# Hybrid block: differential attention, gated linear attention, gated merge, final RMS norm

A Trainium2 kernel in Tile, and a series of changes to it. Each change is traced through the code, then its result is given.

The kernel normalizes 16 meta tokens and 1024 input rows, and holds the transposed result in SBUF as a high and a low part, `u_hi` and `u_lo`. `Stream` is a queue of projection jobs on TensorE whose steps are written between the lines of the main loops by `bg.fill`, and forced by `bg.need` or `bg.drain` before a result is read. The first phase runs four gated-linear-attention heads from pool `s2` while the stream projects queries, keys and values to DRAM. The second runs eight differential-attention heads from `s3`, with `values` of one pair of query tiles pipelined behind `softmax` of the next. The last phase multiplies both branches by gates, merges them, projects and normalizes; Tile derives all waits from tile accesses, and the slots of each tag bound how far work runs ahead.

## The inputs

The reference program's inputs, by name, type and shape:

~~~text
x: float32 [1, 1024, 1024]
meta_tokens: float32 [16, 1024]
norm_w: float32 [1, 1024]
w_in: float32 [1, 1024, 9232]
lam_q1: float32 [1, 64]
lam_k1: float32 [1, 64]
lam_q2: float32 [1, 64]
lam_k2: float32 [1, 64]
da_subln_w: float32 [1, 128]
gla_gate_w2: float32 [1, 16, 512]
gla_gate_b: float32 [1, 512]
gla_norm_w: float32 [1, 256]
w_branch_a: float32 [1, 1024, 1024]
w_branch_b: float32 [1, 1024, 1024]
w_out: float32 [1, 1024, 1024]
final_norm_w: float32 [1024]
~~~

## The kernel

This version passes the check below.

~~~python
import math
from contextlib import ExitStack
import numpy as np
import concourse.bass as bass
import concourse.tile as tile
from concourse import bass_utils, mybir
from concourse._compat import with_exitstack
F32 = mybir.dt.float32
F32R = mybir.dt.float32r
BF16 = mybir.dt.bfloat16
U8 = mybir.dt.uint8
AF = mybir.ActivationFunctionType
ALU = mybir.AluOpType
AX = mybir.AxisListType
PSUM = bass.MemoryType.PSUM
DRAM = bass.MemoryType.DRAM
P = 128
D = 1024
KC = D // P
NM = 16
S = 1024
T = NM + S
H = 8
HJ = 16
GH = 4
EPS = 1e-5
LAM_INIT = 0.8 - 0.6 * math.exp(-0.3 * 0)
LEVELS = (64, 32, 16, 8, 4, 2, 1, 0)
KP = ((0, 346), (346, 348), (694, 346))
GLA_US = (2.25, 2.25, 2.25, 2.25)
DA_US = 0.95
DA_PRE = 20.0
QP = ((NM, 512), (NM + 512, 512))
@with_exitstack
def tile_hybrid_block(
    ctx: ExitStack,
    tc: tile.TileContext,
    x,
    meta,
    norm_w,
    w_col,
    w_row,
    w_lr,
    lamv,
    subln_w,
    gate_w2,
    gate_b,
    gla_w,
    w_ba,
    w_bb,
    w_out,
    fin_w,
    c_ident,
    c_ones,
    c_maskd,
    c_masks,
    c_cos,
    c_sin,
    out,
):
    nc = tc.nc
    mm = nc.tensor.matmul
    act = nc.scalar.activation
    tt = nc.vector.tensor_tensor
    stt = nc.vector.scalar_tensor_tensor
    const = ctx.enter_context(tc.tile_pool(name="const", bufs=1))
    dram = ctx.enter_context(tc.tile_pool(name="dram", bufs=1, space=DRAM))
    uctx = ExitStack()
    upool = uctx.enter_context(tc.tile_pool(name="upool", bufs=1, side="right"))
    pproj = ctx.enter_context(tc.tile_pool(name="pproj", bufs=2, space=PSUM))
    def cload(name, src, shape):
        t = const.tile(shape, F32, name=name)
        nc.sync.dma_start(t, src)
        return t
    ident = cload("ident", c_ident, [P, P])
    nw = cload("nw", norm_w, [P, KC])
    mhalf = const.tile([P, 8], F32, name="mhalf")
    nc.gpsimd.memset(mhalf, -0.5)
    epst = const.tile([P, 1], F32, name="epst")
    nc.gpsimd.memset(epst, EPS)
    nc.scalar.preload_act_table_set("natural_log_exp_and_others")
    u_hi = upool.tile([P, KC, T], F32R, name="u_hi")
    u_lo = upool.tile([P, KC, T], F32R, name="u_lo")
    um = upool.tile([P, KC, 48], F32R, name="um")
    nc.gpsimd.memset(um.bitcast(F32), 0.0)
    d_q = dram.tile([HJ, 2, 64, S], F32, name="d_q")
    d_k = dram.tile([HJ, 2, 64, T], F32, name="d_k")
    d_v = dram.tile([H, P, 9, 2, P], F32, name="d_v")
    d_oa = dram.tile([H, 2, P, S], F32, name="d_oa")
    d_ob = dram.tile([H, 2, P, S], F32, name="d_ob")
    d_g = dram.tile([2, KC, P, S], F32, name="d_g")
    d_mb = dram.tile([KC, P, S], F32, name="d_mb")
    def rstd_small(pool, dst, ss, n, w):
        t = pool.tile([P, w], F32, name="rs_t", tag="rs_t")
        nc.vector.tensor_scalar(t, ss, 1.0 / n, EPS, ALU.mult, ALU.add)
        nc.gpsimd.tensor_tensor(dst, t, mhalf[:, :w], ALU.pow)
    def split(raw, hi, lo):
        nc.scalar.copy(hi, raw)
        tt(lo, raw, hi.bitcast(F32), ALU.subtract)
    wp = {}
    def open_w(es, name, nb):
        wp["pool"], wp["nb"] = es.enter_context(tc.tile_pool(name=name, bufs=1)), nb
    def wload(src, a):
        pool, nb = wp["pool"], wp["nb"]
        raw = pool.tile([P, KC * P], F32, name="w_raw", tag="w_raw", bufs=2)
        hi = pool.tile([P, KC * P], F32R, name="w_hi", tag="w_hi", bufs=nb)
        lo = pool.tile([P, KC * P], F32R, name="w_lo", tag="w_lo", bufs=nb)
        nc.sync.dma_start(raw, src)
        split(raw, hi, lo)
        return (hi.rearrange("p (a b) -> p a b", a=a), lo.rearrange("p (a b) -> p a b", a=a))
    def u_rhs(kc, t0, n):
        return u_hi[:, kc, t0 : t0 + n], u_lo[:, kc, t0 : t0 + n]
    def gemm_cols(w, rhs, pieces, evac):
        whi, wlo = w
        for t0, n in pieces:
            ps = pproj.tile([P, 512], F32, name="ps_proj", tag="proj")
            for kc in range(KC):
                rh, rl = rhs(kc, t0, n)
                mm(ps[:, :n], whi[:, kc], rh, start=kc == 0, stop=False)
                mm(ps[:, :n], whi[:, kc], rl, start=False, stop=False)
                mm(ps[:, :n], wlo[:, kc], rh, start=False, stop=kc == KC - 1)
                if kc == KC - 1:
                    evac(ps[:, :n], t0, n)
                yield n / 512 * 0.65
    def gemm_rows(w, evac, evac_meta):
        for ti in range(9):
            ps = pproj.tile([P, 512], F32, name="ps_proj", tag="proj")
            t0 = NM + P * (ti - 1)
            for kc in range(KC):
                hi, lo = w[kc // 4]
                hi, lo = hi[:, kc % 4], lo[:, kc % 4]
                if ti == 0:
                    mm(ps[:48, :256], um[:, kc], hi, start=kc == 0, stop=False)
                    mm(ps[:48, :256], um[:, kc], lo, start=False, stop=kc == KC - 1)
                    if kc == KC - 1:
                        evac_meta(ps)
                else:
                    uh, ul = u_hi[:, kc, t0 : t0 + P], u_lo[:, kc, t0 : t0 + P]
                    mm(ps[:, :256], uh, hi, start=kc == 0, stop=False)
                    mm(ps[:, :256], ul, hi, start=False, stop=False)
                    mm(ps[:, :256], uh, lo, start=False, stop=kc == KC - 1)
                    if kc == KC - 1:
                        evac(ps[:, :256], ti)
                yield 0.33
    class Stream:
        def __init__(self):
            self.jobs, self.gen, self.done, self.debt, self.ahead = [], None, set(), 0.0, {}
        def add(self, label, srcs, a, run):
            self.jobs.append((label, srcs, a, run))
        def soon(self, jobs):
            i = 1 if self.ahead else 0
            self.jobs[i:i] = jobs
        def _run(self):
            while self.jobs:
                label, srcs, a, run = self.jobs.pop(0)
                w = [self.ahead.pop(id(srcs), None) or wload(srcs[0], a)]
                w += [wload(x, a) for x in srcs[1:]]
                if self.jobs:
                    _, s2, a2, _ = self.jobs[0]
                    self.ahead[id(s2)] = wload(s2[0], a2)
                yield from run(w)
                self.done.add(label)
            self.gen = None
        def _step(self):
            if self.gen is None:
                if not self.jobs:
                    return None
                self.gen = self._run()
            return next(self.gen, None)
        def fill(self, us):
            self.debt += us
            while self.debt > 0:
                c = self._step()
                if c is None:
                    self.debt = 0.0
                    return
                self.debt -= c
        def need(self, label):
            while label not in self.done:
                if self._step() is None:
                    assert label in self.done, label
        def drain(self):
            while self._step() is not None:
                pass
    def cols_job(t, pieces, evac):
        return ([w_col[t]], KC, lambda w: gemm_cols(w[0], u_rhs, pieces, evac))
    def rows_job(g, evac, evac_meta):
        return ([w_row[g, 0], w_row[g, 1]], 4, lambda w: gemm_rows(w, evac, evac_meta))
    def silu(ps, dst):
        act(dst, ps, AF.Exp, scale=-1.0)
        act(dst, dst, AF.Ln, bias=1.0)
        act(dst, dst, AF.Exp, scale=-1.0)
        tt(dst, ps, dst, ALU.mult)
    with tc.tile_pool(name="s1", bufs=1) as s1, tc.tile_pool(name="p1", bufs=3, space=PSUM) as p1:
        groups = [[(meta, NM, 0)]] + [
            [(x[P * i : P * (i + 1)], P, NM + P * i) for i in range(4 * g, 4 * g + 4)] for g in range(2)
        ]
        for tiles in groups:
            xs = []
            for src, n, t0 in tiles:
                xt = s1.tile([P, D], F32, name="xt", tag="xt", bufs=9)
                nc.sync.dma_start(xt[:n], src)
                sq = s1.tile([P, D], F32, name="sq", tag="sq", bufs=2)
                ss = s1.tile([P, 1], F32, name="ss", tag="ss", bufs=4)
                act(sq[:n], xt[:n], AF.Square, accum_out=ss[:n])
                tm = s1.tile([P, 1], F32, name="tm", tag="tm", bufs=4)
                nc.vector.tensor_scalar(tm[:n], ss[:n], 1.0 / D, EPS, ALU.mult, ALU.add)
                rs = s1.tile([P, 1], F32, name="rs", tag="rs", bufs=4)
                nc.gpsimd.tensor_tensor(rs[:n], tm[:n], mhalf[:n, :1], ALU.pow)
                nc.vector.tensor_scalar(xt[:n], xt[:n], rs[:n], None, ALU.mult)
                xs.append((xt, n, t0))
            ng = sum(n for _, n, _ in xs)
            g0 = xs[0][2]
            for kc in range(KC):
                ps = p1.tile([P, 512], F32, name="ps_x", tag="x")
                o = 0
                for xt, n, t0 in xs:
                    nc.tensor.transpose(ps[:, o : o + n], xt[:n, P * kc : P * (kc + 1)], ident[:n, :n])
                    o += n
                hi, lo = u_hi[:, kc, g0 : g0 + ng], u_lo[:, kc, g0 : g0 + ng]
                act(hi, ps[:, :ng], AF.Copy, scale=nw[:, kc : kc + 1])
                stt(lo, ps[:, :ng], nw[:, kc : kc + 1], hi.bitcast(F32), ALU.mult, ALU.subtract)
            if g0 == 0:
                nc.vector.tensor_copy(um[:, :, 0:NM], u_hi[:, :, 0:NM].bitcast(F32))
                nc.vector.tensor_copy(um[:, :, 32 : 32 + NM], u_lo[:, :, 0:NM].bitcast(F32))
    ones = cload("ones", c_ones, [P, P])
    subw = cload("subw", subln_w, [P, 1])
    subw8 = const.tile([P, 1], F32, name="subw8")
    nc.vector.tensor_scalar(subw8, subw, 1.0 - LAM_INIT, None, ALU.mult)
    glaw = cload("glaw", gla_w, [P, 2])
    gateb = cload("gateb", gate_b, [P, GH])
    maskf = cload("maskf", c_maskd, [P, P])
    maskb = const.tile([P, P], BF16, name="maskb")
    nc.vector.tensor_copy(maskb, maskf)
    identb = const.tile([P, P], BF16, name="identb")
    nc.vector.tensor_copy(identb, ident)
    lams = const.tile([P, 4, 64], F32, name="lams")
    nc.sync.dma_start(lams, lamv.partition_broadcast(P))
    lprod = const.tile([P, 2, 64], F32, name="lprod")
    tt(lprod, lams[:, 0:4:2], lams[:, 1:4:2], ALU.mult)
    lsum = const.tile([P, 2], F32, name="lsum")
    nc.vector.tensor_reduce(lsum, lprod, AX.X, ALU.add)
    lexp = const.tile([P, 2], F32, name="lexp")
    act(lexp, lsum, AF.Exp)
    ldif = const.tile([P, 1], F32, name="ldif")
    tt(ldif, lexp[:, 0:1], lexp[:, 1:2], ALU.subtract)
    nlam = const.tile([P, 1], F32, name="nlam")
    nc.vector.tensor_scalar(nlam, ldif, LAM_INIT, -1.0, ALU.add, ALU.mult)
    bg = Stream()
    with ExitStack() as es:
        open_w(es, "w2", 3)
        s2c = es.enter_context(tc.tile_pool(name="s2c", bufs=1))
        w2p = s2c.tile([P, 512], F32R, name="w2p")
        glp = s2c.tile([P, T], F32R, name="glp")
        nc.gpsimd.memset(glp.bitcast(F32), 0.0)
        masks = s2c.tile([P, len(LEVELS), P], U8, name="masks")
        with tc.tile_pool(name="s2a", bufs=1) as s2a:
            lrr = s2a.tile([P, KC, NM], F32, name="lrr")
            nc.sync.dma_start(lrr, w_lr)
            lrw = s2a.tile([P, KC, 48], F32R, name="lrw")
            nc.gpsimd.memset(lrw.bitcast(F32), 0.0)
            nc.scalar.copy(lrw[:, :, 0:NM], lrr)
            tt(lrw[:, :, 32:48], lrr, lrw[:, :, 0:NM].bitcast(F32), ALU.subtract)
            w2r = s2a.tile([P, 512], F32, name="w2r")
            nc.gpsimd.memset(w2r, 0.0)
            for i in range(4):
                nc.sync.dma_start(w2r[32 * i : 32 * i + 16], gate_w2)
            nc.scalar.copy(w2p, w2r)
            w2h = s2a.tile([P, 512], F32R, name="w2h")
            nc.scalar.copy(w2h, w2r)
            tt(w2p[64:128], w2r[64:128], w2h[64:128].bitcast(F32), ALU.subtract)
            for t0, n in KP:
                ps = pproj.tile([P, 512], F32, name="ps_proj", tag="proj")
                for kc in range(KC):
                    mm(ps[:48, :n], lrw[:, kc], u_hi[:, kc, t0 : t0 + n], start=kc == 0, stop=False)
                    mm(ps[:48, :n], lrw[:, kc], u_lo[:, kc, t0 : t0 + n], start=False, stop=kc == KC - 1)
                c = slice(t0, t0 + n)
                g2 = s2a.tile([NM, 348], F32, name="g2", tag="g2", bufs=2)
                nc.scalar.copy(g2[:, :n], ps[32:48, :n])
                g1 = s2a.tile([NM, 348], F32, name="g1", tag="g1", bufs=2)
                tt(g1[:, :n], ps[0:NM, :n], g2[:, :n], ALU.add)
                nc.scalar.copy(glp[0:16, c], g1[:, :n])
                tt(glp[32:48, c], g1[:, :n], glp[0:16, c].bitcast(F32), ALU.subtract)
                nc.scalar.copy(glp[64:80, c], g1[:, :n])
                nc.vector.tensor_copy(glp[96:112, c], glp[32:48, c].bitcast(F32))
            maskr = s2a.tile([P, len(LEVELS), P], F32, name="maskr")
            nc.sync.dma_start(maskr, c_masks)
            nc.vector.tensor_copy(masks, maskr)
        s2 = es.enter_context(tc.tile_pool(name="s2", bufs=1))
        pl = es.enter_context(tc.tile_pool(name="pl", bufs=2, space=PSUM))
        pg = es.enter_context(tc.tile_pool(name="pg", bufs=1, space=PSUM))
        ats = []
        for i in range(2):
            at = s2.tile([P, 4, P], F32, name=f"at{i}")
            nc.gpsimd.memset(at, 0.0)
            ats.append(at)
        heads = {}
        def gla_proj(h):
            d = heads[h] = {"v": {}, "z": {}}
            def ev_k(ps, t0, n):
                if "k" not in d:
                    d["k"] = s2.tile([P, T], F32, name="gk", tag="gk", bufs=2)
                nc.scalar.copy(d["k"][:, t0 : t0 + n], ps)
            def ev_q(ps, t0, n):
                if "q" not in d:
                    d["q"] = s2.tile([P, S], F32, name="gq", tag="gq", bufs=2)
                act(d["q"][:, t0 - NM : t0 - NM + n], ps, AF.Copy, scale=128 ** -0.5)
            def ev_vm(ps):
                t = s2.tile([NM, 256], F32, name="vmt", tag="vmt")
                nc.scalar.copy(t, ps[32:48, :256])
                d["vm"] = s2.tile([NM, 256], F32, name="gvm", tag="gvm", bufs=2)
                tt(d["vm"], ps[:NM, :256], t, ALU.add)
            def ev_v(ps, ti):
                hf = (ti - 1) // 4
                if hf not in d["v"]:
                    d["v"][hf] = s2.tile([P, 4, 256], F32, name="gv", tag="gv", bufs=3)
                nc.scalar.copy(d["v"][hf][:, (ti - 1) % 4], ps)
            d["jobs"] = [
                (("k", h), *cols_job(20 + h, KP, ev_k)),
                (("v", h), *rows_job(4 + h, ev_v, ev_vm)),
                (("q", h), *cols_job(16 + h, QP, ev_q)),
            ]
            d["zjobs"] = []
            for vh in range(2):
                def ev_z(ps, t0, n, vh=vh):
                    z = s2.tile([P, 512], F32, name="gz", tag="gz", bufs=4)
                    silu(ps, z)
                    d["z"][vh, (t0 - NM) // 512] = z
                d["zjobs"].append((("z", h, vh), *cols_job(32 + 2 * h + vh, QP, ev_z)))
        def gla_head(h, us):
            fill = lambda w: bg.fill(us * w)
            d = heads[h]
            bg.soon(d["zjobs"])
            lg = s2.tile([P, T], F32, name="lg", tag="lg")
            for t0, n in KP:
                ps = pl.tile([P, 512], F32, name="ps_g", tag="pl")
                mm(ps[:, :n], w2p[:, P * h : P * (h + 1)], glp[:, t0 : t0 + n], start=True, stop=True)
                c = slice(t0, t0 + n)
                t = s2.tile([P, 348], F32, name="lgt", tag="lgt")
                act(t[:, :n], ps[:, :n], AF.Abs, bias=gateb[:, h : h + 1])
                act(t[:, :n], t[:, :n], AF.Exp, scale=-1.0)
                act(t[:, :n], t[:, :n], AF.Ln, bias=1.0)
                nc.vector.tensor_scalar(lg[:, c], ps[:, :n], gateb[:, h : h + 1], 0.0, ALU.add, ALU.min)
                tt(lg[:, c], lg[:, c], t[:, :n], ALU.subtract)
                fill(0.5)
            bt = lg
            for t0, n in [(0, NM)] + [(NM + P * i, P) for i in range(8)]:
                c = slice(t0, t0 + n)
                nc.vector.tensor_tensor_scan(bt[:, c], ones[:, :n], lg[:, c], 0.0, ALU.mult, ALU.add)
            bg.need(("v", h))
            gk = d["k"]
            dm = s2.tile([P, NM], F32, name="dm", tag="dm")
            tt(dm, bt[:, NM - 1 : NM].to_broadcast([P, NM]), bt[:, :NM], ALU.subtract)
            act(dm, dm, AF.Exp, scale=1.0 / 16)
            tt(dm, dm, gk[:, :NM], ALU.mult)
            pt = pg.tile([P, 4, P], F32, name="ps_t", tag="pt")
            nc.tensor.transpose(pt[:NM, 0], dm, ident)
            kmt = s2.tile([NM, P], F32, name="kmt", tag="kmt")
            nc.scalar.copy(kmt, pt[:NM, 0])
            fill(0.5)
            psd = pg.tile([P, 256], F32, name="ps_d", tag="pd")
            mm(psd, kmt, d["vm"], start=True, stop=True)
            st = s2.tile([P, 256], F32, name="st", tag="st", bufs=3)
            nc.scalar.copy(st, psd)
            fill(0.5)
            bg.need(("q", h))
            gq = d["q"]
            for half in range(2):
                c0 = NM + 512 * half
                bh = bt[:, c0 : c0 + 512]
                kh = gk[:, c0 : c0 + 512]
                qh = gq[:, 512 * half : 512 * (half + 1)]
                gv = d["v"][half]
                at = ats[half]
                eb = s2.tile([P, 512], F32, name="eb", tag="eb", bufs=2)
                act(eb, bh, AF.Exp, scale=1.0 / 16)
                qe = s2.tile([P, 512], F32, name="qe", tag="qe")
                tt(qe, qh, eb, ALU.mult)
                kd = s2.tile([P, 512], F32, name="kd", tag="kd")
                b3 = bh.rearrange("p (n c) -> p n c", c=P)
                nc.gpsimd.tensor_tensor(
                    kd.rearrange("p (n c) -> p n c", c=P),
                    b3[:, :, P - 1 : P].to_broadcast([P, 4, P]),
                    b3,
                    ALU.subtract,
                )
                act(kd, kd, AF.Exp, scale=1.0 / 16)
                tt(kd, kd, kh, ALU.mult)
                def level_x(li):
                    s = LEVELS[li]
                    if not s:
                        return None
                    xl = s2.tile([P, 512], F32, name="xl", tag="xl", bufs=3)
                    x3, l3, k3, q3 = (
                        v.rearrange("p (n c) -> p n c", c=2 * s) for v in (xl, bh, kh, qh)
                    )
                    ref = l3[:, :, s - 1 : s].to_broadcast([P, 256 // s, s])
                    nc.gpsimd.tensor_tensor(x3[:, :, :s], ref, l3[:, :, :s], ALU.subtract)
                    nc.gpsimd.tensor_tensor(x3[:, :, s:], l3[:, :, s:], ref, ALU.subtract)
                    act(xl, xl, AF.Exp, scale=1.0 / 16)
                    tt(x3[:, :, :s], x3[:, :, :s], k3[:, :, :s], ALU.mult)
                    tt(x3[:, :, s:], x3[:, :, s:], q3[:, :, s:], ALU.mult)
                    return xl
                xs = {0: level_x(0)}
                fill(1)
                pt = pg.tile([P, 4, P], F32, name="ps_t", tag="pt")
                for n in range(4):
                    nc.tensor.transpose(pt[:, n], kd[:, P * n : P * (n + 1)], ident)
                kt = s2.tile([P, 4, P], F32, name="kt", tag="kt")
                nc.scalar.copy(kt, pt)
                fill(1)
                for li in range(len(LEVELS)):
                    if li + 1 < len(LEVELS):
                        xs[li + 1] = level_x(li + 1)
                    fill(1)
                    ps = pl.tile([P, 4, P], F32, name="ps_l", tag="pl")
                    xl = xs.pop(li)
                    for n in range(4):
                        c = slice(P * n, P * (n + 1))
                        a, b = (kh, qh) if xl is None else (xl, xl)
                        mm(ps[:, n], a[:, c], b[:, c], start=True, stop=True)
                    nc.vector.copy_predicated(at, masks[:, li : li + 1].to_broadcast([P, 4, P]), ps)
                    fill(1)
                oc = s2.tile([P, 4, 256], F32, name="oc", tag="oc")
                ss = s2.tile([P, 4], F32, name="sso", tag="sso", bufs=2)
                for n in range(4):
                    if n % 2 == 0:
                        po = pg.tile([P, 2, 256], F32, name="ps_o", tag="po")
                    o = po[:, n % 2]
                    mm(o, qe[:, P * n : P * (n + 1)], st, start=True, stop=False)
                    mm(o, at[:, n], gv[:, n], start=False, stop=True)
                    nc.scalar.copy(oc[:, n], o)
                    sqo = s2.tile([P, 256], F32, name="sqo", tag="sqo")
                    act(sqo, o, AF.Square, accum_out=ss[:, n : n + 1])
                    if 4 * half + n < 7:
                        psd = pg.tile([P, 256], F32, name="ps_d", tag="pd")
                        mm(psd, kt[:, n], gv[:, n], start=True, stop=True)
                        st2 = s2.tile([P, 256], F32, name="st", tag="st", bufs=3)
                        stt(st2, st, eb[:, P * n + P - 1 : P * n + P], psd, ALU.mult, ALU.add)
                        st = st2
                    fill(1)
                ro = s2.tile([P, 4], F32, name="ro", tag="ro", bufs=2)
                rstd_small(s2, ro, ss, 256, 4)
                for n in range(4):
                    nc.vector.tensor_scalar(oc[:, n], oc[:, n], ro[:, n : n + 1], None, ALU.mult)
                bg.need(("z", h, 1))
                fill(1)
                for vh in range(2):
                    pt = pg.tile([P, 4, P], F32, name="ps_t", tag="pt")
                    for n in range(4):
                        nc.tensor.transpose(pt[:, n], oc[:, n, P * vh : P * (vh + 1)], ident)
                    ob = s2.tile([P, 512], F32, name="ob", tag="ob")
                    stt(
                        ob, pt.rearrange("p n c -> p (n c)"), glaw[:, vh : vh + 1], d["z"][vh, half], ALU.mult, ALU.mult
                    )
                    store_split(s2, ob, d_ob[2 * h + vh, :, :, 512 * half : 512 * (half + 1)])
                    fill(1)
                if half == 0 and h + 1 < GH:
                    bg.soon(heads[h + 1]["jobs"])
        def store_split(pool, src, dst):
            n = src.shape[-1]
            st = pool.tile([P, 2, 512], F32R, name="qks", tag="qks", bufs=2)
            split(src, st[:, 0, :n], st[:, 1, :n])
            for e in range(2):
                nc.sync.dma_start(dst[e], st[:, e, :n].bitcast(F32))
        def da_qk(base, dst, pieces, lo_t):
            def put(i, raw, t0, n):
                st = s2.tile([P, 2, 512], F32R, name="qks", tag="qks", bufs=2)
                split(raw, st[:, 0, :n], st[:, 1, :n])
                for e in range(2):
                    nc.sync.dma_start(
                        dst[:, e, 8 * i : 8 * i + 8, t0 - lo_t : t0 - lo_t + n], st[:, e, :n].bitcast(F32)
                    )
            def rope(a, b, t0, n):
                cs = s2.tile([P, 512], F32, name="cs", tag="cs")
                nc.sync.dma_start(cs[:, :n], c_cos[:, t0 : t0 + n])
                sn = s2.tile([P, 512], F32, name="sn", tag="sn")
                nc.sync.dma_start(sn[:, :n], c_sin[:, t0 : t0 + n])
                for i, (u, v, op) in enumerate(((a, b, ALU.subtract), (b, a, ALU.add))):
                    t1 = s2.tile([P, 512], F32, name="rt1", tag="rt1")
                    t2 = s2.tile([P, 512], F32, name="rt2", tag="rt2")
                    tt(t1[:, :n], u[:, :n], cs[:, :n], ALU.mult)
                    tt(t2[:, :n], v[:, :n], sn[:, :n], ALU.mult)
                    tt(t1[:, :n], t1[:, :n], t2[:, :n], op)
                    put(i, t1[:, :n], t0, n)
            def run_rope(w):
                for piece in pieces:
                    ab = []
                    def ev(ps, t0, n):
                        r = s2.tile([P, 512], F32, name="rraw", tag="rraw", bufs=2)
                        nc.scalar.copy(r[:, :n], ps)
                        ab.append(r)
                    for i in range(2):
                        yield from gemm_cols(w[i], u_rhs, (piece,), ev)
                    rope(*ab, *piece)
            bg.add(("qk", base, 0), [w_col[base], w_col[base + 1]], KC, run_rope)
            for i in range(2, 8):
                bg.add(
                    ("qk", base, i), *cols_job(base + i, pieces, lambda ps, t0, n, i=i: put(i, ps, t0, n))
                )
        def da_v(g):
            def flush(vs, n, ti):
                for hh in range(2):
                    nc.sync.dma_start(d_v[2 * g + hh, :n, ti], vs[:n, :, P * hh : P * (hh + 1)].bitcast(F32))
            def evm(ps):
                t = s2.tile([NM, 256], F32, name="vmt", tag="vmt")
                nc.scalar.copy(t, ps[32:48, :256])
                t2 = s2.tile([NM, 256], F32, name="vmt2", tag="vmt2")
                tt(t2, ps[:NM, :256], t, ALU.add)
                vs = s2.tile([P, 2, 256], F32R, name="vs", tag="qks", bufs=2)
                split(t2, vs[:NM, 0], vs[:NM, 1])
                flush(vs, NM, 0)
            def ev(ps, ti):
                vs = s2.tile([P, 2, 256], F32R, name="vs", tag="qks", bufs=2)
                split(ps, vs[:, 0], vs[:, 1])
                flush(vs, P, ti)
            bg.add(("da_v", g), *rows_job(g, ev, evm))
        for h in range(GH):
            gla_proj(h)
        bg.soon(heads[0]["jobs"])
        da_qk(8, d_k, KP, 0)
        da_qk(0, d_q, QP, NM)
        for g in range(4):
            da_v(g)
        bg.need(("k", 0))
        for h in range(GH):
            gla_head(h, GLA_US[h])
        bg.drain()
    n_early = 10
    gates = [(br, i) for br in (1, 0) for i in range(KC)]
    def gate_job(pool, br, i):
        def ev(ps, t0, n):
            t = pool.tile([P, 512], F32, name="gst", tag="gst", bufs=2)
            nc.scalar.copy(t, ps)
            nc.sync.dma_start(d_g[br, i, :, t0 - NM : t0 - NM + n], t)
        bg.add(("g", br, i), *cols_job(40 + 8 * br + i, QP, ev))
    last_exp = []
    with ExitStack() as es:
        open_w(es, "w3", 2)
        s3 = es.enter_context(tc.tile_pool(name="s3", bufs=1))
        psS = es.enter_context(tc.tile_pool(name="psS", bufs=2, space=PSUM))
        psT = es.enter_context(tc.tile_pool(name="psT", bufs=1, space=PSUM))
        psV = es.enter_context(tc.tile_pool(name="psV", bufs=1, space=PSUM))
        za, vts = {}, {}
        def za_job(h):
            def ev(ps, t0, n):
                z = s3.tile([P, 512], F32, name="za", tag="za", bufs=4)
                silu(ps, z)
                za[h, (t0 - NM) // 512] = z
            bg.add(("za", h), *cols_job(24 + h, QP, ev))
        gi = 0
        for h in range(H):
            za_job(h)
            while gi < n_early and gi < (h + 1) * n_early / H:
                gate_job(s3, *gates[gi])
                gi += 1
        QK = {}
        def load_head(h):
            vt = s3.tile([P, 9, 2, P], F32R, name="vt", tag="vt", bufs=2)
            nc.gpsimd.dma_start(vt[:NM, 0].bitcast(F32), d_v[h, :NM, 0])
            nc.gpsimd.dma_start(vt[:, 1:].bitcast(F32), d_v[h, :, 1:])
            vts[h] = vt
            for j in range(2):
                hj = 2 * h + j
                kk = s3.tile([P, T], F32R, name="kk", tag="kk", bufs=3)
                nc.gpsimd.dma_start(kk.bitcast(F32), d_k[hj].rearrange("e d t -> (e d) t"))
                qh = s3.tile([P, S], F32R, name="qh", tag="qh", bufs=3)
                ql = s3.tile([P, S], F32R, name="ql", tag="ql", bufs=3)
                for e in range(2):
                    nc.gpsimd.dma_start(qh[64 * e : 64 * e + 64].bitcast(F32), d_q[hj, 0])
                    nc.gpsimd.dma_start(ql[64 * e : 64 * e + 64].bitcast(F32), d_q[hj, 1])
                QK[h, j] = (qh, ql, kk)
        def softmax(h, qt):
            nk = NM + P * (qt + 1)
            qc = slice(P * qt, P * (qt + 1))
            m = s3.tile([P, 2], F32, name="m", tag="m", bufs=2)
            sm = s3.tile([P, 2], F32, name="sm", tag="sm", bufs=2)
            big = nk > 1024
            if big:
                ms = psT.tile([P, 512], F32, name="ps_m", tag="t")
                m2 = s3.tile([P, 2], F32, name="m2", tag="m2", bufs=2)
                sm2 = s3.tile([P, 2], F32, name="sm2", tag="sm2", bufs=2)
            scores = []
            for j in range(2):
                qh, ql, kk = QK[h, j]
                sc = psS.tile([P, 2, 512], F32, name="ps_s", tag="s")
                extra = None
                if nk <= 512:
                    pieces = [(0, nk, sc[:, 0, :nk])]
                    main = (0, nk, sc[:, 0, :nk])
                elif not big:
                    hn = nk // 2
                    pieces = [(0, hn, sc[:, 0, :hn]), (hn, hn, sc[:, 1, :hn])]
                    main = (0, nk, sc[:, :, :hn])
                else:
                    extra = ms[:, NM * j : NM * (j + 1)]
                    pieces = [(NM, 512, sc[:, 0]), (NM + 512, 512, sc[:, 1]), (0, NM, extra)]
                    main = (NM, 1024, sc[:, :, :])
                diag = nk - P
                for k0, n, ps in pieces:
                    has = k0 <= diag < k0 + n
                    mm(ps, qh[:, qc], kk[:, k0 : k0 + n], start=True, stop=False)
                    mm(ps, ql[:, qc], kk[:, k0 : k0 + n], start=False, stop=not has)
                    if has:
                        mm(ps[:, diag - k0 : diag - k0 + P], identb, maskb, start=False, stop=True)
                ax = AX.XY if len(main[2].shape) == 3 else AX.X
                nc.vector.tensor_reduce(m[:, j : j + 1], main[2], ax, ALU.max)
                scores.append((main, extra))
            if big:
                nc.vector.tensor_reduce(m2, ms[:, : 2 * NM].rearrange("p (j n) -> p j n", j=2), AX.X, ALU.max)
                tt(m, m, m2, ALU.max)
            nm = s3.tile([P, 2], F32, name="nm", tag="nm", bufs=2)
            nc.vector.tensor_scalar(nm, m, -0.125, None, ALU.mult)
            pj = []
            for j in range(2):
                (k0, n, ps), extra = scores[j]
                pt = s3.tile([P, T], F32, name=f"p{j}", tag=f"p{j}", bufs=4 if j == 0 else 2)
                dst = pt[:, k0 : k0 + n]
                if len(ps.shape) == 3:
                    dst = dst.rearrange("p (a b) -> p a b", a=2)
                b = nm[:, j : j + 1]
                act(dst, ps, AF.Exp, bias=b, scale=0.125, accum_out=sm[:, j : j + 1])
                if big:
                    act(pt[:, :NM], extra, AF.Exp, bias=b, scale=0.125, accum_out=sm2[:, j : j + 1])
                pj.append(pt)
            if big:
                tt(sm, sm, sm2, ALU.add)
            r = s3.tile([P, 2], F32, name="r", tag="r", bufs=2)
            nc.vector.reciprocal(r, sm)
            c2 = s3.tile([P, 1], F32, name="c2", tag="c2", bufs=2)
            tt(c2, r[:, 1:2], nlam, ALU.mult)
            p1, p2 = pj
            nc.vector.tensor_scalar(p2[:, :nk], p2[:, :nk], c2, None, ALU.mult)
            stt(p1[:, :nk], p1[:, :nk], r[:, 0:1], p2[:, :nk], ALU.mult, ALU.add)
            return p1
        def values(h, pq, ptiles):
            vt = vts[h]
            pv = psV.tile([P, 512], F32, name="ps_v", tag="pv")
            for qi in range(2):
                nc.tensor.transpose(pv[:NM, 256 + P * qi : 256 + P * (qi + 1)], ptiles[qi][:, :NM], ident)
            pm = s3.tile([NM, 2, 256], F32R, name="pm", tag="pm")
            split(pv[:NM, 256:512], pm[:, 0], pm[:, 1])
            def av(dst, vh, vl, th, tl, first, last):
                mm(dst, vh, th, start=first, stop=False)
                mm(dst, vh, tl, start=False, stop=False)
                mm(dst, vl, th, start=False, stop=last)
            for b in range(pq + 1):
                tp = psT.tile([P, 512], F32, name="ps_t", tag="t")
                blocks = []
                o = 0
                for kb in (2 * b, 2 * b + 1):
                    o0 = o
                    for qi in range(2):
                        if kb > 2 * pq + qi:
                            continue
                        nc.tensor.transpose(tp[:, o : o + P], ptiles[qi][:, NM + P * kb : NM + P * (kb + 1)], ident)
                        o += P
                    blocks.append((kb, o0, o - o0))
                th = s3.tile([P, 512], F32R, name="th", tag="th", bufs=2)
                tl = s3.tile([P, 512], F32R, name="tl", tag="tl", bufs=2)
                split(tp[:, :o], th[:, :o], tl[:, :o])
                yield
                if b == 0:
                    av(pv[:, :256], vt[:NM, 0, 0], vt[:NM, 0, 1], pm[:, 0], pm[:, 1], True, False)
                for kb, o0, n in blocks:
                    c = slice(o0, o0 + n)
                    last = b == pq and kb == 2 * b + 1
                    av(pv[:, 256 - n : 256], vt[:, 1 + kb, 0], vt[:, 1 + kb, 1], th[:, c], tl[:, c], False, last)
            osq = s3.tile([P, 256], F32, name="osq", tag="osq", bufs=2)
            act(osq, pv[:, :256], AF.Square)
            yield
            mm(pv[:, 256:512], ones, osq, start=True, stop=True)
            act(osq, pv[:, 256:512], AF.Ln, scale=1.0 / P, bias=epst)
            last_exp.append(act(osq, osq, AF.Exp, scale=-0.5))
            oa = s3.tile([P, 256], F32, name="oa", tag="oa")
            stt(oa, pv[:, :256], subw8, osq, ALU.mult, ALU.mult)
            bg.need(("za", h))
            tt(oa, oa, za[h, pq // 2][:, 256 * (pq % 2) : 256 * (pq % 2) + 256], ALU.mult)
            st = s3.tile([P, 2, 256], F32R, name="oas", tag="oas", bufs=2)
            split(oa, st[:, 0], st[:, 1])
            nc.sync.dma_start(
                d_oa[h, :, :, 256 * pq : 256 * (pq + 1)].rearrange("e p t -> p e t"), st.bitcast(F32)
            )
        fill = lambda w: bg.fill(DA_US * w)
        def steps(gen, n):
            for _ in range(n):
                if next(gen, 0) == 0:
                    return
                fill(1)
        prev = iter(())
        load_head(0)
        bg.fill(DA_PRE)
        for h in range(H):
            for pq in range(4):
                pts = []
                n = (pq if pq else 4) + 1
                for qi in range(2):
                    pts.append(softmax(h, 2 * pq + qi))
                    if pq == 0 and qi == 1 and h + 1 < H:
                        load_head(h + 1)
                    fill(1)
                    steps(prev, n // 2 if qi == 0 else n + 1)
                prev = values(h, pq, pts)
        steps(prev, 99)
        bg.drain()
    last_exp = last_exp[-1]
    with ExitStack() as es:
        open_w(es, "w4", 2)
        s4 = es.enter_context(tc.tile_pool(name="s4", bufs=1))
        s4a = es.enter_context(tc.tile_pool(name="s4a", bufs=16))
        po = es.enter_context(tc.tile_pool(name="po", bufs=2, space=PSUM))
        def pair(pool, name):
            return (
                pool.tile([P, S], F32R, name=name + "h", tag="big"),
                pool.tile([P, S], F32R, name=name + "l", tag="big"),
            )
        def oload(pool, src):
            hl = pair(pool, "o")
            for e in range(2):
                nc.gpsimd.dma_start(hl[e].bitcast(F32), src[e])
            return hl
        for br, i in gates[n_early:]:
            gate_job(s4, br, i)
        bg.fill(1)
        ob = [oload(s4a, d_ob[k]) for k in range(KC)]
        bg.drain()
        uctx.close()
        s4b = es.enter_context(tc.tile_pool(name="s4b", bufs=20))
        oa = [oload(s4b, d_oa[k]) for k in range(KC)]
        def wo_load(k):
            hl = pair(s4b, "wo")
            raw = wp["pool"].tile([P, KC * P], F32, name="w_raw", tag="w_raw", bufs=2)
            nc.sync.dma_start(raw, w_out[P * k : P * (k + 1)])
            split(raw, *hl)
            return hl
        wo = [wo_load(k) for k in range(2)]
        merged = []
        Q2 = ((0, 512), (512, 512))
        def branch(br, i, src, mg):
            def ev(ps, t0, n):
                c = slice(t0, t0 + n)
                g = s4.tile([P, 512], F32, name="gl", tag="gl", bufs=2)
                nc.sync.dma_start(g, d_g[br, i, :, c])
                act(g, g, AF.Sigmoid)
                tt(g, ps, g, ALU.mult)
                if br:
                    nc.sync.dma_start(d_mb[i, :, c], g)
                else:
                    m = s4.tile([P, 512], F32, name="ml", tag="ml", bufs=2)
                    nc.sync.dma_start(m, d_mb[i, :, c])
                    tt(g, g, m, ALU.add)
                    split(g, mg[0][:, c], mg[1][:, c])
            rhs = lambda kc, t0, n: (src[kc][0][:, t0 : t0 + n], src[kc][1][:, t0 : t0 + n])
            bg.add(("y", br, i), [(w_bb if br else w_ba)[i]], KC, lambda w: gemm_cols(w[0], rhs, Q2, ev))
        with tc.issue_after(last_exp.ins):
            for i in range(KC):
                branch(1, i, ob, None)
            bg.drain()
            for i in range(KC):
                mg = pair(s4a, "mg")
                branch(0, i, oa, mg)
                merged.append(mg)
            bg.drain()
        wo += [wo_load(k) for k in range(2, KC)]
        fw = []
        for nh in range(2):
            f = s4.tile([P, 512], F32, name="fw", tag="fw", bufs=2)
            nc.sync.dma_start(f, fin_w[512 * nh : 512 * (nh + 1)].partition_broadcast(P))
            fw.append(f)
        for ti in range(8):
            rows = slice(P * ti, P * (ti + 1))
            xr = []
            ss = s4.tile([P, 2], F32, name="fss", tag="fss", bufs=2)
            for nh, tag in enumerate(("xa", "xb")):
                c = slice(512 * nh, 512 * (nh + 1))
                xt = s4.tile([P, 512], F32, name="xr", tag=tag, bufs=2)
                nc.sync.dma_start(xt, x[rows, c])
                ps = po.tile([P, 512], F32, name="ps_out", tag="o")
                for k in range(KC):
                    mh, ml = merged[k][0][:, rows], merged[k][1][:, rows]
                    mm(ps, mh, wo[k][0][:, c], start=k == 0, stop=False)
                    mm(ps, ml, wo[k][0][:, c], start=False, stop=False)
                    mm(ps, mh, wo[k][1][:, c], start=False, stop=k == KC - 1)
                tt(xt, ps, xt, ALU.add)
                sq = s4.tile([P, 512], F32, name="fsq", tag="fsq")
                act(sq, xt, AF.Square, accum_out=ss[:, nh : nh + 1])
                xr.append(xt)
            st = s4.tile([P, 1], F32, name="fst", tag="fst", bufs=2)
            tt(st, ss[:, 0:1], ss[:, 1:2], ALU.add)
            rs = s4.tile([P, 1], F32, name="frs", tag="frs", bufs=2)
            rstd_small(s4, rs, st, D, 1)
            for nh in range(2):
                nc.vector.scalar_tensor_tensor(xr[nh], xr[nh], rs, fw[nh], ALU.mult, ALU.mult)
                nc.sync.dma_start(out[rows, 512 * nh : 512 * (nh + 1)], xr[nh])
_OUT = (S, D)
def _consts():
    f = np.float32
    c = {}
    c["c_ident"] = np.eye(P, dtype=f)
    c["c_ones"] = np.ones((P, P), f)
    q, k = np.arange(P)[:, None], np.arange(P)[None, :]
    c["c_maskd"] = np.where(k <= q, 0.0, -1e30).astype(f)
    m = np.zeros((P, len(LEVELS), P), f)
    j, t = np.arange(P)[:, None], np.arange(P)[None, :]
    for i, s in enumerate(LEVELS):
        if s:
            m[:, i] = (j // (2 * s) == t // (2 * s)) & (j % (2 * s) < s) & (t % (2 * s) >= s)
        else:
            m[:, i] = j == t
    c["c_masks"] = m
    half = 8
    inv = (np.float64(500000.0) ** (-np.arange(half, dtype=np.float64) / half)).astype(f)
    ang = np.arange(T, dtype=f)[None, :] * inv[:, None]
    c["c_cos"] = np.tile(np.cos(ang.astype(np.float64)).astype(f), (HJ, 1))
    c["c_sin"] = np.tile(np.sin(ang.astype(np.float64)).astype(f), (HJ, 1))
    return c
def _layout(i):
    a = {k: np.asarray(v) for k, v in i.items()}
    w = a["w_in"][0]
    o = np.cumsum([0, 1024, 1024, 1024, 1024, 512, 512, 1024, 1024, 16, 1024, 1024])
    aq, ak, av, az, gq, gk, gv, gz, glr, ga, gb = (w[:, o[n] : o[n + 1]] for n in range(11))
    hj = lambda m: m.reshape(D, HJ, 8, 8).transpose(0, 2, 1, 3).reshape(D, 1024)
    cols = lambda m: m.reshape(KC, P, -1, P).transpose(2, 1, 0, 3)
    wc = np.concatenate([hj(aq), hj(ak), gq, gk, az, gz, ga, gb], axis=1)
    wr = np.concatenate([av, gv], axis=1)
    r = {
        "x": a["x"][0],
        "meta": a["meta_tokens"],
        "norm_w": a["norm_w"][0].reshape(KC, P).T,
        "w_col": cols(wc).reshape(-1, P, KC * P),
        "w_row": wr.reshape(2, 4, P, 8, 256).transpose(3, 0, 2, 1, 4).reshape(8, 2, P, 1024),
        "w_lr": glr.reshape(KC, P, NM).transpose(1, 0, 2),
        "lamv": np.concatenate([a["lam_q1"], a["lam_k1"], a["lam_q2"], a["lam_k2"]], axis=0),
        "subln_w": a["da_subln_w"].reshape(P, 1),
        "gate_w2": a["gla_gate_w2"][0],
        "gate_b": a["gla_gate_b"][0].reshape(GH, P).T,
        "gla_w": a["gla_norm_w"][0].reshape(2, P).T,
        "w_ba": cols(a["w_branch_a"][0]).reshape(KC, P, KC * P),
        "w_bb": cols(a["w_branch_b"][0]).reshape(KC, P, KC * P),
        "w_out": a["w_out"][0],
        "fin_w": a["final_norm_w"],
    }
    r.update(_consts())
    return r
def kernel(**inputs):
    import concourse.bacc as _bacc
    import concourse.tile as _tile
    from concourse.bass_utils import run_bass_kernel_spmd as _run
    nc = _bacc.Bacc("TRN2", target_bir_lowering=False, num_devices=1)
    arrays, args = {}, []
    for name, a in _layout(inputs).items():
        a = np.ascontiguousarray(a)
        arrays[f"in_{name}_dram"] = a
        args.append(nc.dram_tensor(f"in_{name}_dram", a.shape, mybir.dt.from_np(a.dtype), kind="ExternalInput").ap())
    args.append(nc.dram_tensor("out_0_dram", _OUT, F32, kind="ExternalOutput").ap())
    with _tile.TileContext(nc) as tc:
        tile_hybrid_block(tc, *args)
    r = _run(nc, [arrays], core_ids=[0])
    return r.results[0]["out_0_dram"].reshape(1, S, D)
~~~

## The check

Each version is built for the chip and then run in the instruction-level simulator with its race detector on. The run must end, and the outputs must be finite and agree with the reference within bounds. A version can fail by a data race (a PSUM bank conflict among them), a semaphore race, a deadlock, NaN or inf, wrong values, a read of memory that it has not written, or a refusal by the build. The simulator fills memory that was never written with NaN and refuses most reads of bytes that still belong to an earlier tile. Tile gives a tile its slot at its first write; tiles of one tag take their slots in the order in which the code first writes them, while other ready work may be reordered; a deadlock over slots is found when the kernel is built.

## Change 1, to the kernel above

~~~diff
--- before.py
+++ after.py
@@ -27,9 +27,8 @@
 LAM_INIT = 0.8 - 0.6 * math.exp(-0.3 * 0)
 LEVELS = (64, 32, 16, 8, 4, 2, 1, 0)
 KP = ((0, 346), (346, 348), (694, 346))
-GLA_US = (2.25, 2.25, 2.25, 2.25)
-DA_US = 0.95
-DA_PRE = 20.0
+GLA_US = (3.4, 3.4, 3.4, 3.4)
+DA_US = 1.1
 QP = ((NM, 512), (NM + 512, 512))
 @with_exitstack
 def tile_hybrid_block(
@@ -507,11 +506,11 @@
                 nc.scalar.copy(t, ps[32:48, :256])
                 t2 = s2.tile([NM, 256], F32, name="vmt2", tag="vmt2")
                 tt(t2, ps[:NM, :256], t, ALU.add)
-                vs = s2.tile([P, 2, 256], F32R, name="vs", tag="qks", bufs=2)
+                vs = s2.tile([P, 2, 256], F32R, name="vs", tag="vs", bufs=2)
                 split(t2, vs[:NM, 0], vs[:NM, 1])
                 flush(vs, NM, 0)
             def ev(ps, ti):
-                vs = s2.tile([P, 2, 256], F32R, name="vs", tag="qks", bufs=2)
+                vs = s2.tile([P, 2, 256], F32R, name="vs", tag="vs", bufs=2)
                 split(ps, vs[:, 0], vs[:, 1])
                 flush(vs, P, ti)
             bg.add(("da_v", g), *rows_job(g, ev, evm))
@@ -526,7 +525,7 @@
         for h in range(GH):
             gla_head(h, GLA_US[h])
         bg.drain()
-    n_early = 10
+    n_early = 12
     gates = [(br, i) for br in (1, 0) for i in range(KC)]
     def gate_job(pool, br, i):
         def ev(ps, t0, n):
@@ -534,7 +533,7 @@
             nc.scalar.copy(t, ps)
             nc.sync.dma_start(d_g[br, i, :, t0 - NM : t0 - NM + n], t)
         bg.add(("g", br, i), *cols_job(40 + 8 * br + i, QP, ev))
-    last_exp = []
+    last_exp = None
     with ExitStack() as es:
         open_w(es, "w3", 2)
         s3 = es.enter_context(tc.tile_pool(name="s3", bufs=1))
@@ -570,7 +569,7 @@
                     nc.gpsimd.dma_start(qh[64 * e : 64 * e + 64].bitcast(F32), d_q[hj, 0])
                     nc.gpsimd.dma_start(ql[64 * e : 64 * e + 64].bitcast(F32), d_q[hj, 1])
                 QK[h, j] = (qh, ql, kk)
-        def softmax(h, qt):
+        def softmax(h, qt, fill):
             nk = NM + P * (qt + 1)
             qc = slice(P * qt, P * (qt + 1))
             m = s3.tile([P, 2], F32, name="m", tag="m", bufs=2)
@@ -633,7 +632,7 @@
             nc.vector.tensor_scalar(p2[:, :nk], p2[:, :nk], c2, None, ALU.mult)
             stt(p1[:, :nk], p1[:, :nk], r[:, 0:1], p2[:, :nk], ALU.mult, ALU.add)
             return p1
-        def values(h, pq, ptiles):
+        def values(h, pq, ptiles, fill):
             vt = vts[h]
             pv = psV.tile([P, 512], F32, name="ps_v", tag="pv")
             for qi in range(2):
@@ -659,7 +658,7 @@
                 th = s3.tile([P, 512], F32R, name="th", tag="th", bufs=2)
                 tl = s3.tile([P, 512], F32R, name="tl", tag="tl", bufs=2)
                 split(tp[:, :o], th[:, :o], tl[:, :o])
-                yield
+                fill(1)
                 if b == 0:
                     av(pv[:, :256], vt[:NM, 0, 0], vt[:NM, 0, 1], pm[:, 0], pm[:, 1], True, False)
                 for kb, o0, n in blocks:
@@ -668,10 +667,10 @@
                     av(pv[:, 256 - n : 256], vt[:, 1 + kb, 0], vt[:, 1 + kb, 1], th[:, c], tl[:, c], False, last)
             osq = s3.tile([P, 256], F32, name="osq", tag="osq", bufs=2)
             act(osq, pv[:, :256], AF.Square)
-            yield
+            fill(1)
             mm(pv[:, 256:512], ones, osq, start=True, stop=True)
             act(osq, pv[:, 256:512], AF.Ln, scale=1.0 / P, bias=epst)
-            last_exp.append(act(osq, osq, AF.Exp, scale=-0.5))
+            last = act(osq, osq, AF.Exp, scale=-0.5)
             oa = s3.tile([P, 256], F32, name="oa", tag="oa")
             stt(oa, pv[:, :256], subw8, osq, ALU.mult, ALU.mult)
             bg.need(("za", h))
@@ -681,29 +680,21 @@
             nc.sync.dma_start(
                 d_oa[h, :, :, 256 * pq : 256 * (pq + 1)].rearrange("e p t -> p e t"), st.bitcast(F32)
             )
+            return last
         fill = lambda w: bg.fill(DA_US * w)
-        def steps(gen, n):
-            for _ in range(n):
-                if next(gen, 0) == 0:
-                    return
-                fill(1)
-        prev = iter(())
-        load_head(0)
-        bg.fill(DA_PRE)
+        prev = None
         for h in range(H):
+            load_head(h)
             for pq in range(4):
                 pts = []
-                n = (pq if pq else 4) + 1
                 for qi in range(2):
-                    pts.append(softmax(h, 2 * pq + qi))
-                    if pq == 0 and qi == 1 and h + 1 < H:
-                        load_head(h + 1)
+                    pts.append(softmax(h, 2 * pq + qi, fill))
                     fill(1)
-                    steps(prev, n // 2 if qi == 0 else n + 1)
-                prev = values(h, pq, pts)
-        steps(prev, 99)
+                if prev is not None:
+                    values(*prev, fill)
+                prev = (h, pq, pts, )
+        last_exp = values(*prev, fill)
         bg.drain()
-    last_exp = last_exp[-1]
     with ExitStack() as es:
         open_w(es, "w4", 2)
         s4 = es.enter_context(tc.tile_pool(name="s4", bufs=1))
@@ -717,12 +708,11 @@
         def oload(pool, src):
             hl = pair(pool, "o")
             for e in range(2):
-                nc.gpsimd.dma_start(hl[e].bitcast(F32), src[e])
+                nc.sync.dma_start(hl[e].bitcast(F32), src[e])
             return hl
+        ob = [oload(s4a, d_ob[k]) for k in range(KC)]
         for br, i in gates[n_early:]:
             gate_job(s4, br, i)
-        bg.fill(1)
-        ob = [oload(s4a, d_ob[k]) for k in range(KC)]
         bg.drain()
         uctx.close()
         s4b = es.enter_context(tc.tile_pool(name="s4b", bufs=20))
~~~

The change raises `GLA_US` and `DA_US`, gives `vs` its own tag, sets `n_early` to 12, makes `values` a plain function run after both softmaxes, moves `load_head(h)` to each head's start and loads `ob` earlier on `nc.sync`. Two things are to be checked: whether the `s2` phase fits SBUF with the added `vs` slots, and whether `load_head(h)` leaves the pending `values` its `vt`.

Each tile takes its bytes per partition, rounded up to 32. While `s2` is open, `const` holds 3,936 B, `upool` 68,096 B, `w2` with three slots of `w_hi` and `w_lo` 32,768 B, and `s2c` 7,232 B, together 112,032 B. The Trainium skill's page "SBUF — State Buffer" leaves about 208 KiB, or about 212,800 B, after the descriptor scratch, so `s2` can have at most about 100,800 B.

With `vs` inside `qks`, the tags of `s2` come to 98,592 B: `gv` 12,288, `gk` 8,320, `gq`, `gz` and `qks` 8,192 each, `xl` 6,144, the rest 47,264. The new `tag="vs", bufs=2` adds two slots of 2 × 256 × 4 = 2,048 B. The pool then asks for 102,688 B, about 1,900 B more than remains, and the build cannot place `s2`.

`vt` has two slots. At `load_head(h)` the pending call is `(h-1, 3)`, which reads `vts[h-1]`; the new tile takes head h-2's slot, whose last `values` is already written. That place holds, but `s2` has no room.

Verdict: the build refuses it.

Result: the version was refused by the build.

~~~text
ValueError: Not enough space for pool "s2" with 100.28125 kb per partition, max_allocated=0 in MemoryType.SB. There was 98.4375 kb per partition left
  Pool allocated at kernel.py:288
  line 847, in kernel: tile_hybrid_block(tc, *args)
~~~

## Change 2, to the kernel above

~~~diff
--- before.py
+++ after.py
@@ -526,7 +526,7 @@
         for h in range(GH):
             gla_head(h, GLA_US[h])
         bg.drain()
-    n_early = 10
+    n_early = 12
     gates = [(br, i) for br in (1, 0) for i in range(KC)]
     def gate_job(pool, br, i):
         def ev(ps, t0, n):
@@ -534,7 +534,7 @@
             nc.scalar.copy(t, ps)
             nc.sync.dma_start(d_g[br, i, :, t0 - NM : t0 - NM + n], t)
         bg.add(("g", br, i), *cols_job(40 + 8 * br + i, QP, ev))
-    last_exp = []
+    last_exp = None
     with ExitStack() as es:
         open_w(es, "w3", 2)
         s3 = es.enter_context(tc.tile_pool(name="s3", bufs=1))
@@ -570,7 +570,7 @@
                     nc.gpsimd.dma_start(qh[64 * e : 64 * e + 64].bitcast(F32), d_q[hj, 0])
                     nc.gpsimd.dma_start(ql[64 * e : 64 * e + 64].bitcast(F32), d_q[hj, 1])
                 QK[h, j] = (qh, ql, kk)
-        def softmax(h, qt):
+        def softmax(h, qt, fill):
             nk = NM + P * (qt + 1)
             qc = slice(P * qt, P * (qt + 1))
             m = s3.tile([P, 2], F32, name="m", tag="m", bufs=2)
@@ -633,7 +633,7 @@
             nc.vector.tensor_scalar(p2[:, :nk], p2[:, :nk], c2, None, ALU.mult)
             stt(p1[:, :nk], p1[:, :nk], r[:, 0:1], p2[:, :nk], ALU.mult, ALU.add)
             return p1
-        def values(h, pq, ptiles):
+        def values(h, pq, ptiles, fill):
             vt = vts[h]
             pv = psV.tile([P, 512], F32, name="ps_v", tag="pv")
             for qi in range(2):
@@ -659,7 +659,7 @@
                 th = s3.tile([P, 512], F32R, name="th", tag="th", bufs=2)
                 tl = s3.tile([P, 512], F32R, name="tl", tag="tl", bufs=2)
                 split(tp[:, :o], th[:, :o], tl[:, :o])
-                yield
+                fill(1)
                 if b == 0:
                     av(pv[:, :256], vt[:NM, 0, 0], vt[:NM, 0, 1], pm[:, 0], pm[:, 1], True, False)
                 for kb, o0, n in blocks:
@@ -668,10 +668,10 @@
                     av(pv[:, 256 - n : 256], vt[:, 1 + kb, 0], vt[:, 1 + kb, 1], th[:, c], tl[:, c], False, last)
             osq = s3.tile([P, 256], F32, name="osq", tag="osq", bufs=2)
             act(osq, pv[:, :256], AF.Square)
-            yield
+            fill(1)
             mm(pv[:, 256:512], ones, osq, start=True, stop=True)
             act(osq, pv[:, 256:512], AF.Ln, scale=1.0 / P, bias=epst)
-            last_exp.append(act(osq, osq, AF.Exp, scale=-0.5))
+            last = act(osq, osq, AF.Exp, scale=-0.5)
             oa = s3.tile([P, 256], F32, name="oa", tag="oa")
             stt(oa, pv[:, :256], subw8, osq, ALU.mult, ALU.mult)
             bg.need(("za", h))
@@ -681,29 +681,21 @@
             nc.sync.dma_start(
                 d_oa[h, :, :, 256 * pq : 256 * (pq + 1)].rearrange("e p t -> p e t"), st.bitcast(F32)
             )
+            return last
         fill = lambda w: bg.fill(DA_US * w)
-        def steps(gen, n):
-            for _ in range(n):
-                if next(gen, 0) == 0:
-                    return
-                fill(1)
-        prev = iter(())
-        load_head(0)
-        bg.fill(DA_PRE)
+        prev = None
         for h in range(H):
+            load_head(h)
             for pq in range(4):
                 pts = []
-                n = (pq if pq else 4) + 1
                 for qi in range(2):
-                    pts.append(softmax(h, 2 * pq + qi))
-                    if pq == 0 and qi == 1 and h + 1 < H:
-                        load_head(h + 1)
+                    pts.append(softmax(h, 2 * pq + qi, fill))
                     fill(1)
-                    steps(prev, n // 2 if qi == 0 else n + 1)
-                prev = values(h, pq, pts)
-        steps(prev, 99)
+                if prev is not None:
+                    values(*prev, fill)
+                prev = (h, pq, pts, )
+        last_exp = values(*prev, fill)
         bg.drain()
-    last_exp = last_exp[-1]
     with ExitStack() as es:
         open_w(es, "w4", 2)
         s4 = es.enter_context(tc.tile_pool(name="s4", bufs=1))
@@ -717,12 +709,11 @@
         def oload(pool, src):
             hl = pair(pool, "o")
             for e in range(2):
-                nc.gpsimd.dma_start(hl[e].bitcast(F32), src[e])
+                nc.sync.dma_start(hl[e].bitcast(F32), src[e])
             return hl
+        ob = [oload(s4a, d_ob[k]) for k in range(KC)]
         for br, i in gates[n_early:]:
             gate_job(s4, br, i)
-        bg.fill(1)
-        ob = [oload(s4a, d_ob[k]) for k in range(KC)]
         bg.drain()
         uctx.close()
         s4b = es.enter_context(tc.tile_pool(name="s4b", bufs=20))
~~~

The change turns `values` from a generator into a function called after both softmaxes, loads each head at its own start, drops the `DA_PRE` fill, sets `n_early` to 12 and issues the `ob` loads earlier on `nc.sync`. Two things are to be checked: whether the pending `values` keeps its `vt` and `p0` tiles until read, and whether the `ob` loads can wait on `nc.sync` without blocking work they depend on.

`load_head(h)` stands where `prev` is `(h-1, 3, pts)`. `vt` has `bufs=2`, so tile h takes the slot of tile h-2, whose last reader, `values` for `(h-2, 3)`, was written after the first two softmaxes of head h-1. `p0` has four slots and a pair of query tiles uses two. When one pair writes its two, the pair before it is pending and the pair before that has already had its `values`. `kk`, `qh` and `ql` have three slots; head h replaces tiles that only softmaxes of earlier heads read. The pending tiles stay whole.

The eight `oload` calls write 16 `big` tiles and `s4a` has 16 slots. They wait on the `d_ob` stores of the first phase and on the users of the `w3` and `s3` bytes, all written above, no later than by the attention phase's `bg.drain()`. Their first reader is `branch(1, ...)`. The four gate jobs queued behind them on `nc.sync` use `u_hi`, `u_lo`, `w4` and `gst`, and no `ob` load waits on any of these four. `uctx.close()` still follows the drain, so no circle forms.

Verdict: it passes the check.

Result: the version passed the check.

## Change 3, on top of change 2

~~~diff
--- before.py
+++ after.py
@@ -27,9 +27,8 @@
 LAM_INIT = 0.8 - 0.6 * math.exp(-0.3 * 0)
 LEVELS = (64, 32, 16, 8, 4, 2, 1, 0)
 KP = ((0, 346), (346, 348), (694, 346))
-GLA_US = (2.25, 2.25, 2.25, 2.25)
-DA_US = 0.95
-DA_PRE = 20.0
+GLA_US = (3.4, 3.4, 3.4, 3.4)
+DA_US = 1.1
 QP = ((NM, 512), (NM + 512, 512))
 @with_exitstack
 def tile_hybrid_block(
~~~

The change raises the background fill rates `GLA_US` and `DA_US` and deletes the constant `DA_PRE`. Two things are to be checked: whether the `qks`, `gz`, `gv` and `za` slots can still be released in the order in which the faster stream first writes their tiles, and whether no remaining line reads `DA_PRE`.

The rates decide only at which lines `fill` writes stream steps. `put`, `store_split` and the `ev` and `evm` of `da_v` each fill a `qks` tile and issue its stores with no `yield` between, so earlier tiles' readers stand above the next first write. `gz` has four slots for a head's four tiles, and `bg.soon(d["zjobs"])` opens `gla_head(h)`, below every read of head h-1. `gv` has three slots; the next head's jobs enter after half 0 of head h, so the tiles displaced are half 1 of head h-1 and half 0 of head h, both read above. For these tags code order is a feasible schedule at any rate.

`za` has four slots and two tiles a head. Head h+2's tile may be written first and wait on `values` of head h. The stream takes slots of `w_raw`, `w_hi`, `w_lo`, `proj`, `gst` and `za`; attention takes none of these and needs from the stream only `za[h]`, so it advances and frees the slot.

The version it starts from has no `bg.fill(DA_PRE)`; the surviving reads are `GLA_US[h]` and `DA_US * w`.

Verdict: it passes the check.

Result: the version passed the check.

## Change 4, to the kernel above

~~~diff
--- before.py
+++ after.py
@@ -86,8 +86,8 @@
     d_q = dram.tile([HJ, 2, 64, S], F32, name="d_q")
     d_k = dram.tile([HJ, 2, 64, T], F32, name="d_k")
     d_v = dram.tile([H, P, 9, 2, P], F32, name="d_v")
-    d_oa = dram.tile([H, 2, P, S], F32, name="d_oa")
-    d_ob = dram.tile([H, 2, P, S], F32, name="d_ob")
+    d_oa = dram.tile([H, P, S], F32, name="d_oa")
+    d_ob = dram.tile([H, P, S], F32, name="d_ob")
     d_g = dram.tile([2, KC, P, S], F32, name="d_g")
     d_mb = dram.tile([KC, P, S], F32, name="d_mb")
     def rstd_small(pool, dst, ss, n, w):
@@ -449,20 +449,14 @@
                     pt = pg.tile([P, 4, P], F32, name="ps_t", tag="pt")
                     for n in range(4):
                         nc.tensor.transpose(pt[:, n], oc[:, n, P * vh : P * (vh + 1)], ident)
-                    ob = s2.tile([P, 512], F32, name="ob", tag="ob")
+                    ob = s2.tile([P, 512], F32, name="ob", tag="ob", bufs=2)
                     stt(
                         ob, pt.rearrange("p n c -> p (n c)"), glaw[:, vh : vh + 1], d["z"][vh, half], ALU.mult, ALU.mult
                     )
-                    store_split(s2, ob, d_ob[2 * h + vh, :, :, 512 * half : 512 * (half + 1)])
+                    nc.sync.dma_start(d_ob[2 * h + vh, :, 512 * half : 512 * (half + 1)], ob)
                     fill(1)
                 if half == 0 and h + 1 < GH:
                     bg.soon(heads[h + 1]["jobs"])
-        def store_split(pool, src, dst):
-            n = src.shape[-1]
-            st = pool.tile([P, 2, 512], F32R, name="qks", tag="qks", bufs=2)
-            split(src, st[:, 0, :n], st[:, 1, :n])
-            for e in range(2):
-                nc.sync.dma_start(dst[e], st[:, e, :n].bitcast(F32))
         def da_qk(base, dst, pieces, lo_t):
             def put(i, raw, t0, n):
                 st = s2.tile([P, 2, 512], F32R, name="qks", tag="qks", bufs=2)
@@ -528,15 +522,16 @@
         bg.drain()
     n_early = 10
     gates = [(br, i) for br in (1, 0) for i in range(KC)]
-    def gate_job(pool, br, i):
+    def gate_job(br, i):
         def ev(ps, t0, n):
-            t = pool.tile([P, 512], F32, name="gst", tag="gst", bufs=2)
+            t = gpool.tile([P, 512], F32, name="gst", tag="gst", bufs=2)
             nc.scalar.copy(t, ps)
             nc.sync.dma_start(d_g[br, i, :, t0 - NM : t0 - NM + n], t)
         bg.add(("g", br, i), *cols_job(40 + 8 * br + i, QP, ev))
     last_exp = []
+    open_w(ctx, "w3", 2)
+    gpool = ctx.enter_context(tc.tile_pool(name="gpool", bufs=1))
     with ExitStack() as es:
-        open_w(es, "w3", 2)
         s3 = es.enter_context(tc.tile_pool(name="s3", bufs=1))
         psS = es.enter_context(tc.tile_pool(name="psS", bufs=2, space=PSUM))
         psT = es.enter_context(tc.tile_pool(name="psT", bufs=1, space=PSUM))
@@ -552,8 +547,10 @@
         for h in range(H):
             za_job(h)
             while gi < n_early and gi < (h + 1) * n_early / H:
-                gate_job(s3, *gates[gi])
+                gate_job(*gates[gi])
                 gi += 1
+        for g in gates[n_early:]:
+            gate_job(*g)
         QK = {}
         def load_head(h):
             vt = s3.tile([P, 9, 2, P], F32R, name="vt", tag="vt", bufs=2)
@@ -672,15 +669,11 @@
             mm(pv[:, 256:512], ones, osq, start=True, stop=True)
             act(osq, pv[:, 256:512], AF.Ln, scale=1.0 / P, bias=epst)
             last_exp.append(act(osq, osq, AF.Exp, scale=-0.5))
-            oa = s3.tile([P, 256], F32, name="oa", tag="oa")
+            oa = s3.tile([P, 256], F32, name="oa", tag="oa", bufs=2)
             stt(oa, pv[:, :256], subw8, osq, ALU.mult, ALU.mult)
             bg.need(("za", h))
             tt(oa, oa, za[h, pq // 2][:, 256 * (pq % 2) : 256 * (pq % 2) + 256], ALU.mult)
-            st = s3.tile([P, 2, 256], F32R, name="oas", tag="oas", bufs=2)
-            split(oa, st[:, 0], st[:, 1])
-            nc.sync.dma_start(
-                d_oa[h, :, :, 256 * pq : 256 * (pq + 1)].rearrange("e p t -> p e t"), st.bitcast(F32)
-            )
+            nc.sync.dma_start(d_oa[h, :, 256 * pq : 256 * (pq + 1)], oa)
         fill = lambda w: bg.fill(DA_US * w)
         def steps(gen, n):
             for _ in range(n):
@@ -702,10 +695,8 @@
                     steps(prev, n // 2 if qi == 0 else n + 1)
                 prev = values(h, pq, pts)
         steps(prev, 99)
-        bg.drain()
     last_exp = last_exp[-1]
     with ExitStack() as es:
-        open_w(es, "w4", 2)
         s4 = es.enter_context(tc.tile_pool(name="s4", bufs=1))
         s4a = es.enter_context(tc.tile_pool(name="s4a", bufs=16))
         po = es.enter_context(tc.tile_pool(name="po", bufs=2, space=PSUM))
@@ -716,24 +707,21 @@
             )
         def oload(pool, src):
             hl = pair(pool, "o")
-            for e in range(2):
-                nc.gpsimd.dma_start(hl[e].bitcast(F32), src[e])
+            raw = s4.tile([P, S], F32, name="oraw", tag="oraw", bufs=2)
+            nc.sync.dma_start(raw, src)
+            split(raw, *hl)
             return hl
-        for br, i in gates[n_early:]:
-            gate_job(s4, br, i)
-        bg.fill(1)
         ob = [oload(s4a, d_ob[k]) for k in range(KC)]
         bg.drain()
         uctx.close()
         s4b = es.enter_context(tc.tile_pool(name="s4b", bufs=20))
-        oa = [oload(s4b, d_oa[k]) for k in range(KC)]
+        oa = []
         def wo_load(k):
             hl = pair(s4b, "wo")
             raw = wp["pool"].tile([P, KC * P], F32, name="w_raw", tag="w_raw", bufs=2)
             nc.sync.dma_start(raw, w_out[P * k : P * (k + 1)])
             split(raw, *hl)
             return hl
-        wo = [wo_load(k) for k in range(2)]
         merged = []
         Q2 = ((0, 512), (512, 512))
         def branch(br, i, src, mg):
@@ -755,6 +743,10 @@
         with tc.issue_after(last_exp.ins):
             for i in range(KC):
                 branch(1, i, ob, None)
+            for k in range(KC):
+                bg.fill(10.4)
+                oa.append(oload(s4b, d_oa[k]))
+            wo = [wo_load(k) for k in range(2)]
             bg.drain()
             for i in range(KC):
                 mg = pair(s4a, "mg")
~~~

The change stores `d_oa` and `d_ob` unsplit and splits them on load, keeps `w3` and a new `gpool` open to the end, queues all gates in the attention phase without its final drain, and loads `oa` between branch fills. Two things are to be checked: whether jobs left in `bg` use only open pools, and whether `w3`, `gpool`, `s4`, `s4a` and `s4b` fit SBUF together.

Jobs run in queue order: `za_job(7)` is followed by one early gate and the six of `gates[n_early:]`. `values` calls `bg.need(("za", h))`, and `steps(prev, 99)` exhausts `values` for `(7, 3)` inside the `with` that owns `s3`. All `za` jobs are therefore done when `s3` closes, and only gate jobs can remain. They use `w3` and `gpool`, both entered on `ctx`, `pproj`, and `u_hi` and `u_lo`, which `uctx.close()` frees after `bg.drain()`. Every pool they touch is open.

Per partition, `const` has 3,936 B, `upool` 68,096, `w3` 24,576, `gpool` 4,096, `s4` with `oraw` 30,944 and `s4a` 65,536: 197,184 of about 212,800 B. After `uctx.close()`, `s4b` with 81,920 B replaces `upool`: 211,008 B. Attention totals 204,128 B with its `s3` of 103,424, and the second `ob` slot brings the first phase to 212,672 B. All fit.

The stores match `[H, P, S]`, `oload` splits each row block itself, and 16 `oa` plus four `wo` tiles fill the 20 slots of `s4b` exactly.

Verdict: it passes the check.

Result: the version passed the check.

## Change 5, on top of change 3

~~~diff
--- before.py
+++ after.py
@@ -723,7 +723,6 @@
             nc.sync.dma_start(raw, w_out[P * k : P * (k + 1)])
             split(raw, *hl)
             return hl
-        wo = [wo_load(k) for k in range(2)]
         merged = []
         Q2 = ((0, 512), (512, 512))
         def branch(br, i, src, mg):
@@ -745,6 +744,10 @@
         with tc.issue_after(last_exp.ins):
             for i in range(KC):
                 branch(1, i, ob, None)
+            for k in range(KC):
+                bg.fill(10.4)
+                oa.append(oload(s4b, d_oa[k]))
+            wo = [wo_load(k) for k in range(2)]
             bg.drain()
             for i in range(KC):
                 mg = pair(s4a, "mg")
~~~

The change moves the loading of the first two `wo` pairs into the `issue_after` block and adds there a loop that calls `bg.fill(10.4)` and appends an `oload` of each `d_oa[k]` to `oa`. Two things are to be checked: whether every `big` tile of `s4b` gets one of the 20 slots without waiting on a later reader, and whether `oa[0]` to `oa[7]` stay intact until `branch(0, ...)` reads them.

The line `oa = [oload(s4b, d_oa[k]) for k in range(KC)]` still stands above the block, so 16 `big` tiles hold 16 of the 20 slots. The loop appends eight more pairs, `oa[8]` to `oa[15]`. `rhs` indexes `src[kc]` with `kc` in `range(KC)`, 0 to 7, so an appended tile has one accessor, the load that writes it, and its slot returns when that load completes. These 16 tiles pass through the four free slots. Then `wo[0]` and `wo[1]` take four until the last loop. The 12 tiles of `wo[2]` to `wo[7]` follow the block's second `bg.drain()`, below every read of `oa`, with 16 slots returning. No first write waits on a reader below it.

The tiles of `oa[0]` to `oa[7]` have readers in all eight `branch(0, ...)` jobs, and a slot is released only after all its accessors. Appending leaves indices 0 to 7 alone. `bg.fill(10.4)` steps only `branch(1, ...)` jobs, which read `ob` in `s4a`. `wo_load` writes and splits its `w_raw` in one call, so sharing that tag with the stream is safe.

Verdict: it passes the check.

Result: the version passed the check.
